# A change to a kernel

A Trainium2 kernel in raw Bass. Each change is traced through the code before it is run; then its result is given, and at the end why.

## The inputs

From the reference program:

~~~python
D_MODEL = 1024
BATCH = 1
SEQ = 1024
DEPTH = 1
ML_WIDTH = D_MODEL // 2
ML_HEADS = 4
ML_HEAD_DIM = ML_WIDTH // ML_HEADS
ML_CHUNK = 128
G_WIDTH = D_MODEL // 4
G_HEADS = 4
G_HEAD_DIM = G_WIDTH // G_HEADS
G_CHUNK = 128
C_WIDTH = D_MODEL // 4
C_GROUPS = 4
CONV_WIDTH = 31
MIX_WIDTH = ML_WIDTH + G_WIDTH + C_WIDTH
P_IN = 4 * ML_WIDTH + 2 * ML_HEADS + 2 * G_WIDTH + 2 * C_WIDTH
N_EXPERTS = 16
N_GROUPS = 4
EXPERTS_PER_GROUP = N_EXPERTS // N_GROUPS
TOP_K = 2
D_EXPERT = D_MODEL // 2
DEEPNORM_ALPHA = (2.0 * DEPTH) ** 0.25
DEEPNORM_BETA = (8.0 * DEPTH) ** -0.25
LN_EPS = 1e-5
kernel_name = "hybrid_mlstm_gmlp_conv_groupmoe_deepnorm"
~~~

The reference program's inputs, by name, type and shape:

~~~text
x: float32 [1, 1024, 1024]
w_in: float32 [1, 1024, 3080]
b_in: float32 [1, 3080]
mlstm_norm_w: float32 [1, 512]
gmlp_norm_w: float32 [1, 256]
gmlp_norm_b: float32 [1, 256]
gmlp_ws: float32 [1, 4, 128, 128]
gmlp_bs: float32 [1, 4, 128]
conv_w: float32 [1, 31, 256]
conv_b: float32 [1, 256]
conv_norm_w: float32 [1, 256]
conv_norm_b: float32 [1, 256]
w_out: float32 [1, 1024, 1024]
ln1_w: float32 [1, 1024]
ln1_b: float32 [1, 1024]
router_w: float32 [1024, 16]
router_b: float32 [16]
w_gate: float32 [1, 16, 1024, 512]
w_up: float32 [1, 16, 1024, 512]
w_down: float32 [1, 16, 512, 1024]
ln2_w: float32 [1, 1024]
ln2_b: float32 [1, 1024]
~~~

## The kernel

This version passes the check below. Parts that the changes do not touch are left out, as marked.

~~~python
from contextlib import ExitStack
import concourse.bass as bass
import numpy as np
from concourse import mybir
F32 = mybir.dt.float32
F32R = mybir.dt.float32r
I32 = mybir.dt.int32
BF16 = mybir.dt.bfloat16
ALU = mybir.AluOpType
AF = mybir.ActivationFunctionType
AX = mybir.AxisListType
P = 128
# ... lines 13 to 15 left out
T = SEQ // P
# ... lines 17 to 23 left out
NE = 16
# ... lines 25 to 54 left out
def chunk_steps(eng, step, own=None):
# ... lines 56 to 80 left out
    def link(self, ins):
        self.eng.wait_ge(self.sem, self.done(ins))
# ... lines 83 to 87 left out
def hybrid_kernel(nc, x, w_in, b_in, mlstm_norm_w, gmlp_norm_w, gmlp_norm_b, gmlp_ws, gmlp_bs,
# ... lines 89 to 91 left out
    with ctx:
# ... lines 93 to 129 left out
        work = sb("work", [P, NF])
        used = {"a": 0, "b": 0, "c": 0, "d": 0}
        def at(phase, *shape):
            n = int(np.prod(shape))
            o = used[phase]
            used[phase] = o + n
            assert used[phase] <= NF, (phase, used[phase])
            v = work[:, o:o + n]
            if len(shape) == 2:
                v = v.rearrange("p (a b) -> p a b", a=shape[0])
            elif len(shape) == 3:
                v = v.rearrange("p (a b c) -> p a b c", a=shape[0], b=shape[1])
            return v
# ... lines 143 to 149 left out
            o = small_used[0]
            small_used[0] = o + n
            assert o + n <= SMALL, o + n
            v = small[:, o:o + n]
            if len(shape) == 2:
                v = v.rearrange("p (a b) -> p a b", a=shape[0])
            elif len(shape) == 3:
                v = v.rearrange("p (a b c) -> p a b c", a=shape[0], b=shape[1])
            return v
        NC_ = T * HEADS
        uS = sm(NC_)
        w4 = sm(4, NC_)
        logits = sm(T, NE)
        cols = sm(80)
        convw = cols[:, 0:2 * TAPS].rearrange("p (f j) -> p f j", f=2)
        convc = cols[:, 2 * TAPS:2 * TAPS + 6].rearrange("p (i f) -> p i f", i=3)
        bs_col = cols[:, 68:72]
        bq_fm = cols[:, 72:80]
        slot = sm(2, T)
        gatew = sm(2, T)
        st_a = sm(T, 6)
        mv_a = sm(T, 2)
        rs_a = sm(T)
        st_b = sm(HEADS, 6)
        mv_b = sm(HEADS, 2)
        rs_b = sm(HEADS)
        den = sm(HEADS)
        st_c = sm(2, 6)
        mv_c = sm(2)
        rs_c = sm(1)
        mv_f = sm(T, 2)
        rs_f = sm(T)
        shift_f = sm(T)
        rb = sm(NE)
        i_lo = sm(P)
        i_desc = sm(NE)
        i_thr = sm(T - 1)
        i_tok = sm(T)
        tok1 = sb("tile_tokens", [P, 1], I32)[:, :]
        parts = sb("slot_parts", [P, 2, 2, T], I32)
        sloti = sb("slot_index", [P, 2, T], I32)
        tok = sb("token_index", [P, 32], I32)
        ntiles = sb("extra_tiles", [1, 3], I32)
        place = sm(NE // 2)
        b_tm = at("a", 5, 512)
        mlw = at("a", MLW)
        gnw = at("a", 2, GW)
        wsT = at("a", HEADS, P)
        ev = at("a", 4, 512)
        ug = at("a", T, GW)
        gates = at("a", T, 2 * HEADS)
        wsl = ev[:, 2, :].rearrange("p (h n) -> p h n", h=HEADS)
        packed = ev[0:80, 3, 0:P]
        gt = at("a", 10, NC_)
        gT = at("a", 3, P)
        grow = at("a", 5, NC_)
        spare = arena[:, 4096:8192]
        halves = lambda v: v.rearrange("p (h n) -> p h n", h=HEADS)
        XRb = [XR, WR[:, 16384:16384 + 2 * KC * P].rearrange("p (h k n) -> p h k n", h=2, k=KC)]
        def halves(v):
            return v.rearrange("p (h n) -> p h n", h=HEADS)
        kT = at("b", HEADS, P)
        vw = at("b", HEADS, DH + 1)
        num = at("b", HEADS, DH + 1)
        hb0 = at("b", GW)
        nmask = at("b", P)
        used["b"] = 4 * 512
        og0 = at("b", HEADS, DH)
        ha = at("b", HEADS, DH)
        C = at("b", HEADS, DH + 1)
        rw = at("b", KC, NE)
        used["b"] = 5 * 512 + MLW + 2 * GW + HEADS * P
        ln1 = at("b", 2, D)
        kin = [at("b", HEADS, DH), halves(spare[:, 0:MLW])]
        qin = [at("b", HEADS, P), halves(spare[:, MLW:2 * MLW])]
        nm = [at("b", HEADS, P), halves(spare[:, 2 * MLW:3 * MLW])]
        vau = [at("b", HEADS, DH + 1), halves(spare[:, 2304:2304 + HEADS * (DH + 1)])]
        og = [og0, halves(spare[:, 3 * MLW:4 * MLW])]
        hbin = [hb0, spare[:, 4 * MLW:4 * MLW + GW]]
        xin = [rows[:, 0], rows[:, 3]]
# ... lines 230 to 235 stand in the diff
        disp = whole[:, 2 * T * (P + 64):2 * T * (P + 64) + T * NE].rearrange("p (t e) -> p t e", t=T)
        ones_bf = whole[:, 2 * T * (P + 64) + T * NE:2 * T * (P + 64) + T * NE + P]
        stri = whole[:, 2 * T * (P + 64) + T * NE + P:2 * T * (P + 64) + T * NE + 2 * P]
        pairs = at("c", T * NG, 6)
        gsc = at("c", T, NG)
        gsel = at("c", T, NG)
        mx = at("c", T)
        cnt = at("c", 5, NE)
        more_than = at("c", NE, T - 1)
        partf = at("c", 2, 2, T)
        hot_tile = at("c", 2 * T, 32)
        tok_sum = at("c", 64)
        packing = at("c", 2, NE // 2)[0:1]
        packed_sum = at("c", 2)[0:1]
        sil = at("d", DE)
        hid = at("d", DE)
        xe = at("d", D)
        ys = at("d", D)
        ln2 = at("d", 2, D)
        last_rows = at("d", D)
        psum = ctx.enter_context(nc.psum_tensor("banks", [P, 8, 512], F32))
        def bank(i):
            return psum[:, i, :]
        def by_rows(v):
            return v.partition_broadcast(P)
        bias_loads = [(b_tm[:, i, 0:w], by_rows(b_in[0, c:c + w])) for i, (c, w) in
                       enumerate(((C_GATE, 2 * HEADS + GW), (C_GV, GW), (C_K, MLW), (C_V, MLW), (C_O, MLW)))]
        first_bias, small_loads = bias_loads[0], bias_loads[1:]
        small_loads += [(wsl, gmlp_ws[0].rearrange("h t s -> t h s")),
                        (mlw, by_rows(mlstm_norm_w[0])), (gnw[:, 0, :], by_rows(gmlp_norm_w[0])), (gnw[:, 1, :], by_rows(gmlp_norm_b[0])),
                        (packed[0:TAPS, :], conv_w[0, :, 0:P]), (packed[TAPS:2 * TAPS, :], conv_w[0, :, P:CW]),
                        (packed[68:72, :], gmlp_bs[0]),
                        (packed[72:76, :], b_in[0, C_Q:C_Q + MLW].rearrange("(f p) -> f p", p=P)),
                        (packed[76:80, :], b_in[0, C_CA:C_CA + 2 * CW].rearrange("(f p) -> f p", p=P)),
                        (rb, by_rows(router_b))]
        small_loads += [(packed[62 + 2 * i:64 + 2 * i, :], v[0].rearrange("(f p) -> f p", p=P)) for i, v in enumerate((conv_b, conv_norm_w, conv_norm_b))]
        SMALL_LOADS = len(small_loads)
        st_full = [sem(f"stage{i}_loaded") for i in range(UNITS)]
        small_in, bias_in = sem("small_loaded"), sem("first_bias_loaded")
        made = sem("constants_made")
        xt_ready, xt_hi, xt_lo = sem("x_transposed"), sem("x_hi"), sem("x_lo")
        w_hi, w_lo, w_free = sem("weights_hi"), sem("weights_lo"), sem("weights_used")
        proj_done, proj_read = sem("projected"), sem("projection_read")
        act_done = sem("projection_activated")
        og_ready = sem("output_gate_ready")
        ev_out = [sem(f"spill{i}_stored") for i in range(4)]
        dve_own, act_own = sem("dve_own"), sem("act_own")
        ws_ready, ws_read = sem("ws_transposed"), sem("ws_copied")
        gv_stats, gv_rstd, z_ready, z_mixed, hb_ready, hb_out = (
            sem(n) for n in ("gv_stats", "gv_rstd", "z_ready", "z_mixed", "hb_ready", "hb_stored"))
        g_ln, g_logf, g_sums, g_u, g_uT, g_cm, g_back, g_m, g_bc, g_w, g_we, g_wk, g_nmT, g_nm, nm_out = (
            sem(n) for n in ("gate_log", "logf_ready", "gate_sums", "gate_u", "gate_u_transposed",
                             "cummax_ready", "cummax_back", "m_ready", "m_broadcast", "gate_args", "gate_weights",
                             "state_weights", "negM_transposed", "negM_rows", "negM_stored"))
        cv_sum, cv_mid, cv_sq, cv_var, cv_rstd, cv_norm, cv_done = (
            sem(n) for n in ("conv_sums", "conv_centred", "conv_squares", "conv_variance", "conv_rstd",
                             "conv_normed", "conv_branch_done"))
        kq_in, v_in, nm_in, og_hb_in, x_in = (
            [sem(f"{n}_loaded{b}") for b in range(2)] for n in ("kq", "v", "negM", "gate_hb", "x"))
        fin_std, fin_norm = sem("ln2_deviation"), sem("ln2_normed")
        y_summed, taps_done = sem("out_projection_summed"), sem("taps_done")
        ones_col = sem("value_ones_column")
        kT_ps, kT_sb, nm_masked, e_sb, st_ps, pt_sb, ii_ps, inter_sb, num_sb, vw_sb, state_ps, c_sb = (
            sem(n) for n in ("k_transposed", "kT_copied", "negM_masked", "decays_ready", "scores_ready",
                             "weighted_scores_ready", "numerators_ready", "inter_scaled", "numerators_summed",
                             "weighted_v_ready", "state_products_ready", "state_updated"))
        h_stats, h_std, ha_ready, hT_ps, xr_hi, xr_lo, y_half = (
            sem(n) for n in ("head_stats", "head_deviation", "ha_ready", "h_transposed", "h_hi", "h_lo", "out_projected"))
        r_stats, r_std, x1_ready, x1_out, x1T_ps, x1T_sb, lg_ps, lg_read = (
            sem(n) for n in ("ln1_stats", "ln1_deviation", "x1_ready", "x1_stored", "x1_transposed", "x1T_copied",
                             "logits_ready", "logits_read"))
        ln1_in, ln2_in = sem("ln1_rows_loaded"), sem("ln2_rows_loaded")
        rt_exp, dispatch_ready, rank_ps, hot_ready, tok_ps, tok_ready = (
            sem(n) for n in ("router_exp", "dispatch_ready", "ranks_ready", "one_hots_ready", "tokens_summed", "tokens_ready"))
        xw_hi, xw_lo, xw_used = sem("expert_hi"), sem("expert_lo"), sem("expert_units_used")
        idx_ready, xe_in, xeT_ps, xe_hi, xe_lo = (
            sem(n) for n in ("tile_tokens_ready", "rows_gathered", "rows_transposed", "rows_hi", "rows_lo"))
        y_fill = sem("unused_rows_filled")
        gate_ps, up_ps, sil_sb, hid_sb, hidT_ps, hr_hi, hr_lo, y_ps, y_sb, y_out = (
            sem(n) for n in ("gate_ready", "up_ready", "silu_ready", "hidden_ready", "hidden_transposed", "hidden_hi",
                             "hidden_lo", "down_ready", "down_copied", "down_stored"))
        x1_back, y_in, stored = ([sem(f"{n}{i}") for i in range(SETS)] for n in ("x1_reloaded", "expert_rows_gathered", "stored"))
        x1_scaled, fin_stats, fin_rstd, scaled_ready, out_ready = (
            sem(n) for n in ("x1_scaled", "ln2_stats", "ln2_rstd", "ln2_scaled", "result_ready"))
        block = ctx.enter_context(nc.Block())
        waits_passed = sem("waits_passed")
        def wait_apart(eng, signal, count):
            eng.wait_ge(signal, count)
            eng.sem_inc(waits_passed, 1)
        def staged_unit(n):
# ... lines 326 to 349 left out
        def each_tile(eng, regs, body, own=None):
            g_reg, low, high = (eng.alloc_register(f"{regs}_{n}") for n in ("tile", "counts", "later_counts"))
            eng.reg_mov(g_reg, 0)
            for i, reg in enumerate((low, high)):
                eng.reg_mov(reg, eng.value_load(ntiles[0:1, i:i + 1], min_val=0, max_val=WORD))
# ... lines 355 to 379 left out
        def sp_experts(sp):
# ... lines 381 to 388 left out
            tiles = sp.value_load(ntiles[0:1, 2:3], min_val=NE, max_val=TILES_MAX)
            filled = sp.alloc_register("filled")
            sp.reg_mov(filled, 0)
            with sp.Fori(tiles, TILES_MAX + 1) as i:
                j = sp.snap(i, min_val=NE, max_val=TILES_MAX)
                sp.dma_start(y_dram[bass.ds(j * P, P), :].rearrange("p (k n) -> p k n", k=KC),
                             ones[:, :].unsqueeze(1).to_broadcast([P, KC, P])).then_inc(y_fill, 16)
# ... lines 396 to 418 left out
        def pool_experts(pool, own):
# ... lines 420 to 450 left out
            for t in range(T):
# ... lines 452 to 454 left out
                pool.tensor_tensor(final(t, 0), final(t, 0), ln2[:, 1, :], ALU.add).then_inc(out_ready, 1)
        def pe_experts(pe):
# ... lines 457 to 466 left out
            for i in range(2 * T):
                last = pe.matmul(bank(2)[:, 0:64], hot_lo[:, i, :], hot_hi[:, i, :], start=(i == 0), stop=(i == 2 * T - 1))
# ... lines 469 to 512 left out
                    if last_tile and f < FC - 1:
                        last.then_inc(xw_used, 1)
                last.then_inc(y_ps, 1)
            transpose_rows(0)
            each_tile(pe, "pe", body)
        def act_experts(act, own):
            act.wait_ge(lg_read, PRIMED + T)
            act.activation(rt[:, 0], logits, AF.Exp, scale=-1.0).then_inc(rt_exp, 1)
            def split_hi(e, u, before):
                act.wait_ge(st_full[u], (e + (BEFORE[u] + 1)) * 16)
                if before:
                    wait_unit_used(act, u, *before)
                act.activation(unit_split(u, 0), unit_slot(u), AF.Copy).then_inc(xw_hi, 1)
            act.wait_ge(y_half, 2 * T)
            for u in range(8):
                split_hi(0, u, None)
            def rows_hi(j):
                act.wait_ge(xeT_ps, j + 1)
                act.activation(XR[:, 0], psum[:, 4:6, :].rearrange("p a (k n) -> p (a k) n", n=P), AF.Copy).then_inc(xe_hi, 1)
            rows_hi(0)
            for u in range(8, UNITS):
                split_hi(0, u, None)
            def hidden_hi(g, a):
                act.wait_ge(hidT_ps, 2 * g + a + 1)
                act.activation(HR[:, 0, 2 * a:2 * a + 2], bank(hidT_bank[a])[:, 0:DH2].rearrange("p (f n) -> p f n", f=2), AF.Copy).then_inc(hr_hi, 1)
            def body(e, g, last_tile, more):
                def split(*units):
                    if last_tile and more:
                        for u in units:
                            split_hi(e + 1, u, (e, g))
                act.wait_ge(gate_ps, g + 1)
                act.activation(sil, bank(0), AF.Silu).then_inc(sil_sb, 1)
                split(0, 1, 2)
                hidden_hi(g, 0)
                split(3)
                hidden_hi(g, 1)
                act.wait_ge(up_ps, 2 * g + 2)
                rows_hi(g + 1)
                split(4, 5, 6)
                act.wait_ge(y_ps, g + 1)
                act.wait_ge(y_out, PRIMED + g * 16)
                act.activation(ys, psum[:, 2:4, :].rearrange("p a n -> p (a n)"), AF.Copy).then_inc(y_sb, 1)
                act.wait_ge(y_sb, PRIMED + g + 1)
                act.dma_start(y_dram[bass.ds(g * P, P), :], ys).then_inc(y_out, 16)
                split(7, 8, 9, 10, 11)
            each_tile(act, "act", body, own)
            def scale_x1(t):
                act.wait_ge(x1_back[t % SETS], 16 * (t // SETS + 1))
                act.activation(final(t, 2), final(t, 2), AF.Copy, scale=ALPHA).then_inc(x1_scaled, 1)
            scale_x1(0)
            scale_x1(1)
            for t in range(T):
                act.wait_ge(fin_stats, t + 1)
                act.activation(rs_f[:, t:t + 1], mv_f[:, t, 1:2], AF.Sqrt, bias=LN_EPS).then_inc(fin_std, 1)
                if t + 2 < T:
                    scale_x1(t + 2)
                act.wait_ge(fin_rstd, t + 1)
                act.activation(final(t, 1), final(t, 2), AF.Identity, scale=rs_f[:, t:t + 1], bias=shift_f[:, t:t + 1]).then_inc(fin_norm, 1)
        def dve_experts(dve, own):
            def rtv(i):
                return rt[:, i]
            def grp(v):
                return v.rearrange("p t (g e) -> p (t g) e", g=NG)
            def over(v, n):
                return v.unsqueeze(2).to_broadcast([P, T, n])
            dve.tensor_copy(ones_bf, ones[:, :])
            dve.tensor_tensor(stri, tri[:, :], ident[:, :], ALU.subtract)
            dve.wait_ge(rt_exp, 1)
            dve.wait_ge(small_in, 16 * SMALL_LOADS)
            own.link(dve.tensor_scalar(rtv(0), rtv(0), 1.0, None, ALU.add))
            own.link(dve.reciprocal(rtv(0), rtv(0)))
            own.link(dve.tensor_tensor(rtv(1), rtv(0), rb.unsqueeze(1).to_broadcast([P, T, NE]), ALU.add))
            v = grp(rtv(1))
            dve.tensor_tensor(pairs[:, :, 0:3], v[:, :, 0:3], v[:, :, 1:4], ALU.add)
            dve.tensor_tensor(pairs[:, :, 3:5], v[:, :, 0:2], v[:, :, 2:4], ALU.add)
            own.link(dve.tensor_tensor(pairs[:, :, 5:6], v[:, :, 0:1], v[:, :, 3:4], ALU.add))
            own.link(dve.tensor_reduce(gsc.rearrange("p t g -> p (t g)"), pairs, AX.X, ALU.max))
            def first_max(dst, src, desc, n):
                own.link(dve.tensor_reduce(mx, src, AX.X, ALU.max))
                own.link(dve.tensor_tensor(dst, src, over(mx, n), ALU.is_equal))
# ... lines 593 to 598 stand in the diff
            own.link(dve.tensor_scalar(gsel, gsel, 1.0, -NEG, ALU.subtract, ALU.mult))
            own.link(dve.tensor_tensor(grp(rtv(2)), grp(rtv(2)), gflat.unsqueeze(2).to_broadcast([P, T * NG, EG]), ALU.add))
            first_max(rtv(3), rtv(2), i_desc, NE)
            own.link(dve.scalar_tensor_tensor(rtv(2), rtv(3), -3.0e38, rtv(2), ALU.mult, ALU.add))
            first_max(rtv(4), rtv(2), i_desc, NE)
            dve.tensor_tensor(disp, rtv(3), rtv(4), ALU.add).then_inc(dispatch_ready, 1)
            dve.wait_ge(rank_ps, 1)
            own.link(dve.tensor_copy(cnt[:, 0, :], bank(1)[:, 0:NE]))
# ... lines 607 to 626 stand in the diff
            own.link(dve.tensor_copy(partf, parts[:, :, :, :]))
            dve.tensor_tensor(hot_lo, i_lo.unsqueeze(1).to_broadcast([P, 2 * T, P]),
                              partf[:, 0].rearrange("p a t -> p (a t)").unsqueeze(2).to_broadcast([P, 2 * T, P]), ALU.is_equal)
            own.link(dve.tensor_tensor(hot_tile, i_lo[:, 0:32].unsqueeze(1).to_broadcast([P, 2 * T, 32]),
                                       partf[:, 1].rearrange("p a t -> p (a t)").unsqueeze(2).to_broadcast([P, 2 * T, 32]), ALU.is_equal))
            dve.tensor_scalar(hot_hi[:, :, 0:32], hot_tile, i_tok[:, 0:1], None, ALU.mult)
# ... lines 633 to 644 stand in the diff
            def split_lo(e, u):
                dve.wait_ge(xw_hi, e * UNITS + u + 1)
                dve.tensor_tensor(unit_split(u, 1), unit_slot(u), unit_split(u, 0).bitcast(F32), ALU.subtract).then_inc(xw_lo, 1)
            def rows_lo(j):
                dve.wait_ge(xe_hi, j + 1)
                dve.tensor_tensor(XR[:, 1], psum[:, 4:6, :].rearrange("p a (k n) -> p (a k) n", n=P), XR[:, 0].bitcast(F32),
                                  ALU.subtract).then_inc(xe_lo, 1)
            for u in range(6):
                split_lo(0, u)
            rows_lo(0)
            for u in range(6, UNITS):
                split_lo(0, u)
            def hidden(g, a):
                half = slice(a * DH2, (a + 1) * DH2)
                dve.wait_ge(up_ps, 2 * g + a + 1)
                dve.wait_ge(sil_sb, g + 1)
                dve.tensor_tensor(hid[:, half], sil[:, half], bank(up_bank[a])[:, 0:DH2], ALU.mult).then_inc(hid_sb, 1)
            def hidden_lo(g, a):
                dve.wait_ge(hr_hi, 2 * g + a + 1)
                dve.tensor_tensor(HR[:, 1, 2 * a:2 * a + 2], bank(hidT_bank[a])[:, 0:DH2].rearrange("p (f n) -> p f n", f=2),
                                  HR[:, 0, 2 * a:2 * a + 2].bitcast(F32), ALU.subtract).then_inc(hr_lo, 1)
            def body(e, g, last_tile, more):
                def split(*units):
                    if last_tile and more:
                        for u in units:
                            split_lo(e + 1, u)
                split(0)
                hidden(g, 0)
                split(1, 2)
                hidden_lo(g, 0)
                hidden(g, 1)
                split(3)
                hidden_lo(g, 1)
                rows_lo(g + 1)
                split(4, 5, 6, 7, 8, 9, 10, 11)
            each_tile(dve, "dve", body, own)
            def gated(t, i):
                xr = final(t, 2)
                return dve.scalar_tensor_tensor(xr, final(t, i), gatew[:, i, t:t + 1], xr, ALU.mult, ALU.add)
            for t in range(T + 1):
                if t < T:
                    dve.wait_ge(x1_scaled, t + 1)
                    dve.wait_ge(y_in[t % SETS], 32 * (t // SETS + 1))
                    first = own.done(gated(t, 0))
                if t > 0:
                    r = rs_f[:, t - 1:t]
                    dve.wait_ge(fin_std, t)
                    own.link(dve.reciprocal(r, r))
                    dve.scalar_tensor_tensor(shift_f[:, t - 1:t], mv_f[:, t - 1, 0:1], -1.0, r, ALU.mult, ALU.mult).then_inc(fin_rstd, 1)
                if t < T:
                    dve.wait_ge(dve_own, first)
                    own.link(gated(t, 1))
                    for i in range(2):
                        last = dve.bn_stats(st_c[:, i, :], final(t, 2)[:, i * 512:(i + 1) * 512])
                    wait_apart(dve, dve_own, own.done(last))
                    dve.bn_aggr(mv_f[:, t, :], st_c).then_inc(fin_stats, 1)
                if t == 1:
                    dve.wait_ge(ln2_in, 32)
                if t > 0:
                    dve.wait_ge(fin_norm, t)
                    dve.tensor_tensor(final(t - 1, 0), final(t - 1, 1), ln2[:, 0, :], ALU.mult).then_inc(scaled_ready, 1)
        @block.sync
        def _(sp):
            def load_x_tile(t):
                sp.dma_start(stage[:, t, :], x_tiles[t]).then_inc(st_full[t], 16)
            load_x_tile(0)
            n = 0
            for c0, width in GROUPS:
                for u in range(4):
                    if 4 <= n < 12:
                        sp.wait_ge(xt_ready, n % 8 + 1)
                    elif n >= 12:
                        sp.wait_ge(w_lo, n - 8 + 1)
                    sp.dma_start(staged_unit(n)[:, 0:2 * width].rearrange("p (k n) -> p k n", k=2),
                                 win_v[:, 2 * u:2 * u + 2, c0:c0 + width]).then_inc(st_full[staged_slot(n)], 16)
                    n += 1
                if n == 4:
                    for t in range(1, T):
                        load_x_tile(t)
            for k in range(KC):
# ... lines 725 to 779 left out
        def _(pool):
# ... lines 781 to 789 left out
            for i in range(NE // 2):
                pool.memset(place[:, i:i + 1], float(T ** i))
# ... lines 792 to 796 left out
            for dst, src in small_loads:
                pool.dma_start(dst, src).then_inc(small_in, 16)
# ... lines 799 to 801 left out
            def mask(ch):
                v = nm[ch.b]
                pool.wait_ge(nm_in[ch.b], 16 * ch.r + 16)
                pool.tensor_tensor(v, v, nmask.unsqueeze(1).to_broadcast([P, HEADS, P]), ALU.add).then_inc(nm_masked, 1)
            def weigh_v(ch):
# ... lines 807 to 810 left out
                pool.tensor_tensor(vw, vau[b], w4[:, 0, bass.ds(ch.c * HEADS, HEADS)].unsqueeze(2).to_broadcast([P, HEADS, DH + 1]),
                                   ALU.mult).then_inc(vw_sb, 1)
            s = 0
            for g in range(3, 7):
                for j in range(JOBS):
# ... lines 816 to 819 left out
                    if g == 3:
                        dst = q_dram[:, j // 2, (j % 2) * 512:(j % 2) * 512 + 512]
                    else:
                        dst = (k_dram, v_dram, og_dram)[g - 4][j * P:(j + 1) * P, :]
                    pool.dma_start(dst, ev[:, s % 4, :]).then_inc(ev_out[s % 4], 16)
# ... lines 825 to 1038 left out
        def _(act):
# ... lines 1040 to 1126 left out
            def deviation(dst, var, eps, stats, count, signal):
                act.wait_ge(stats, count)
                act.activation(dst, var, AF.Sqrt, bias=eps).then_inc(signal, 1)
# ... lines 1130 to 1175 left out
        def _(dve):
# ... lines 1177 to 1199 left out
            for g in range(2):
                for t in range(T):
# ... lines 1202 to 1207 left out
                    if g == 0:
                        o = 2 * HEADS
                        dve.tensor_tensor(gates[:, t, :], bank(t % 4)[:, 0:o], b_tm[:, 0, 0:o], ALU.add)
                    if n >= 2:
                        dve.wait_ge(act_done, n - 1)
                    dve.tensor_tensor(ev[:, t % 2, 0:GW], bank(t % 4)[:, o:o + GW], b_tm[:, g, o:o + GW], ALU.add).then_inc(proj_read, 1)
# ... lines 1214 to 1229 left out
            def gate_sums():
# ... lines 1231 to 1234 left out
                dve.tensor_tensor(gt[:, 6, :], gt[:, 4, :], uS, ALU.add).then_inc(g_u, 1)
            for j in range(JOBS):
# ... lines 1237 to 1242 left out
                if f >= 2:
                    dve.tensor_scalar(acc[:, f - 2, half * 512:half * 512 + 512], bank(j % 4), bq_fm[:, 4 + f:5 + f], None,
                                      ALU.add).then_inc(proj_read, 1)
                else:
                    dve.wait_ge(act_done, 2 * T + 4)
                    dve.scalar_tensor_tensor(cpad[:, f, TAPS - 1 + half * 512:TAPS - 1 + half * 512 + 512], bank(j % 4),
                                             bq_fm[:, 4 + f:5 + f], acc[:, f, half * 512:half * 512 + 512],
                                             ALU.add, ALU.mult).then_inc(proj_read, 1)
# ... lines 1251 to 1254 left out
            def tap(i):
                for f in range(2):
                    if i == 0:
                        last = dve.tensor_scalar(acc[:, f, :], cpad[:, f, 0:SEQ], convw[:, f, 0:1], convc[:, 0, f:f + 1], ALU.mult, ALU.add)
                    else:
                        last = dve.scalar_tensor_tensor(acc[:, f, :], cpad[:, f, i:i + SEQ], convw[:, f, i:i + 1], acc[:, f, :],
                                                        ALU.mult, ALU.add)
# ... lines 1262 to 1264 left out
            def z_norm():
                dve.wait_ge(gv_rstd, 1)
                for t in range(T):
                    last = dve.tensor_scalar(gvs[:, t, :], gvs[:, t, :], mv_a[:, t, 0:1], rs_a[:, t:t + 1], ALU.subtract, ALU.mult)
                own.link(last)
                own.link(dve.tensor_tensor(gvs, gvs, gnw[:, 0:1, :].to_broadcast([P, T, GW]), ALU.mult))
                dve.tensor_tensor(gvs, gvs, gnw[:, 1:2, :].to_broadcast([P, T, GW]), ALU.add).then_inc(z_ready, 1)
            def cummax():
                dve.wait_ge(g_uT, 1)
                own.link(dve.tensor_tensor_scan(gT[0:NC_, 0, :], gT[0:NC_, 2, :], bank(5)[0:NC_, 128:256], -3.0e38, ALU.add, ALU.max))
                dve.tensor_reduce(gT[0:NC_, 1, 0:1], bank(5)[0:NC_, 256:384], AX.X, ALU.max).then_inc(g_cm, 1)
            def m_scan():
# ... lines 1277 to 1280 left out
                for h in range(HEADS):
                    last = dve.tensor_tensor_scan(grow[0:1, 1, h:NC_:HEADS], gt[0:1, 4, h:NC_:HEADS], grow[0:1, 0, h:NC_:HEADS], 0.0,
                                                  ALU.add, ALU.max)
                own.link(last)
                dve.tensor_copy(grow[0:1, 2, HEADS:NC_], grow[0:1, 1, 0:NC_ - HEADS]).then_inc(g_m, 1)
            def mix_z(h):
                dve.wait_ge(z_mixed, h + 1)
                v = ug[:, :, h * GHD:(h + 1) * GHD]
                dve.scalar_tensor_tensor(v, bank((4, 6, 7, 4)[h]).rearrange("p (t n) -> p t n", t=T), bs_col[:, h:h + 1], v,
                                         ALU.add, ALU.mult).then_inc(hb_ready, 1)
            def gate_args():
# ... lines 1292 to 1295 left out
                own.link(dve.tensor_tensor(gt[:, 5, :], gt[:, 4, :], gt[:, 9, :], ALU.add))
                dve.tensor_tensor(w4[:, 1, :], gt[:, 5, :], gt[:, 8, :], ALU.subtract)
                dve.tensor_tensor(w4[:, 2, :], gt[:, 9, :], gt[:, 7, :], ALU.subtract)
                dve.scalar_tensor_tensor(w4[:, 3, :], gt[:, 3, :], -1.0, gt[:, 7, :], ALU.mult, ALU.subtract)
                dve.tensor_scalar(gt[:, 0, :], gt[:, 7, :], -1.0, None, ALU.mult).then_inc(g_w, 1)
            def weigh_og(j):
                s = j % 4
                dve.wait_ge(act_done, 2 * T + 4 + j + 1)
                dve.tensor_tensor(ev[:, s, :], ev[:, s, :], mlw, ALU.mult).then_inc(og_ready, 1)
            cvr = gvs.rearrange("p t n -> p (t n)").rearrange("p (f n) -> p f n", f=2)
            s, taps = 0, 1
            for g in range(3, 7):
                for j in range(JOBS):
# ... lines 1309 to 1315 left out
                    if g == 3:
                        dve.tensor_scalar(ev[:, s % 4, :], bank(j % 4), bq_fm[:, j // 2:j // 2 + 1], None, ALU.add).then_inc(proj_read, 1)
                    else:
                        dve.tensor_tensor(ev[:, s % 4, :], bank(j % 4), b_tm[:, g - 2, :], ALU.add).then_inc(proj_read, 1)
# ... lines 1320 to 1340 left out
                    if g == 6 and j == 3:
                        dve.wait_ge(g_we, 1)
                        dve.tensor_scalar(w4[:, 0, :], w4[:, 0, :], KSCALE, None, ALU.mult).then_inc(g_wk, 1)
                    if g == 6 and j >= 1:
                        weigh_og(j - 1)
                    if g == 6 and j == 2:
                        dve.wait_ge(cv_sum, 1)
                        for f in range(2):
                            last = dve.scalar_tensor_tensor(acc[:, f, :], psum[:, 6:8, :].rearrange("p a n -> p (a n)"), -1.0 / CW,
                                                            acc[:, f, :], ALU.mult, ALU.add)
                        last.then_inc(cv_mid, 1)
                    if g == 6 and j == 6:
                        dve.wait_ge(cv_rstd, 1)
                        for f in range(2):
                            last = dve.tensor_tensor(acc[:, f, :], acc[:, f, :], cvr[:, 0, :], ALU.mult)
# ... lines 1356 to 1362 left out
            def weigh_scores(ch):
# ... lines 1364 to 1366 left out
                dve.scalar_tensor_tensor(v, bank(1).rearrange("p (h n) -> p h n", h=HEADS), KSCALE, v, ALU.mult, ALU.mult).then_inc(pt_sb, 1)
            def residual1(ch, half):
# ... lines 1369 to 1371 left out
                dve.scalar_tensor_tensor(v, v, ALPHA, bank(6 + half), ALU.mult, ALU.add).then_inc(y_summed, 1)
# ... lines 1373 to 1378 left out
            def norm1(ch):
# ... lines 1380 to 1382 left out
                own.link(dve.tensor_scalar(v, v, mv_c[:, 0:1], rs_c, ALU.subtract, ALU.mult))
            def scale1(ch):
                v = xin[ch.b]
                dve.wait_ge(ln1_in, 48)
                own.link(dve.tensor_tensor(v, v, ln1[:, 0, :], ALU.mult))
                dve.wait_ge(x1_out, PRIMED + 16 * ch.c)
                dve.wait_ge(x1T_ps, PRIMED + ch.c)
                dve.tensor_tensor(x1s, v, ln1[:, 1, :], ALU.add).then_inc(x1_ready, 1)
            def sum_numerators(ch):
                dve.wait_ge(inter_sb, ch.c + 1)
                for i in range(2):
                    v = num[:, 2 * i:2 * i + 2, :]
                    last = dve.tensor_tensor(v, psum[:, 2 + i, 0:2 * (DH + 1)].rearrange("p (h n) -> p h n", h=2), v, ALU.add)
                last.then_inc(num_sb, 1)
            def update_state(ch):
                dve.wait_ge(state_ps, ch.c + 1)
                for h in range(HEADS):
                    o = (h % 2) * (DH + 1)
                    last = dve.scalar_tensor_tensor(C[:, h, :], C[:, h, :], w4[:, 1, bass.ds(ch.c * HEADS + h, 1)],
                                                    psum[:, 4 + h // 2, o:o + DH + 1], ALU.mult, ALU.add)
                last.then_inc(c_sb, 1)
            def divide(ch):
                dve.wait_ge(num_sb, ch.c + 1)
                d = num[:, :, DH:DH + 1]
                own.link(dve.scalar_tensor_tensor(den.unsqueeze(2), d, -1.0, d, ALU.mult, ALU.max))
# ... lines 1408 to 1411 left out
                own.link(dve.tensor_tensor(ha, num[:, :, 0:DH], den.unsqueeze(2).to_broadcast([P, HEADS, DH]), ALU.mult))
# ... lines 1413 to 1418 left out
            def finish_h(ch):
                dve.wait_ge(h_std, ch.c + 1)
                own.link(dve.reciprocal(rs_b, rs_b))
                for h in range(HEADS):
                    last = dve.tensor_scalar(ha[:, h, :], ha[:, h, :], mv_b[:, h, 0:1], rs_b[:, h:h + 1], ALU.subtract, ALU.mult)
                own.link(last)
                dve.wait_ge(og_hb_in[ch.b], 32 * ch.r + 32)
                dve.tensor_tensor(ha, ha, og[ch.b], ALU.mult).then_inc(ha_ready, 1)
            def read_logits(ch):
                dve.wait_ge(lg_ps, PRIMED + ch.c + 1)
                dve.tensor_copy(logits[:, bass.ds(ch.c, 1), :], bank(2)[:, 0:NE].unsqueeze(1)).then_inc(lg_read, 1)
# ... lines 1430 to 1488 left out
~~~

## The check

Each version is built for the chip and then run in the instruction-level simulator with its race detector on. The run must end, and the outputs must be finite and agree with the reference within bounds. A version can fail by a data race, a semaphore race, a deadlock, NaN or inf, wrong values, a read of memory that it has not written, or a refusal by the build. The simulator fills memory that was never written with NaN and refuses most reads of bytes that still belong to an earlier tile.

## Change 1, to the kernel above

~~~diff
--- before.py
+++ after.py
@@ -230,6 +230,7 @@
         x1s, x1T = rows[:, 1], rows[:, 2]
         rt = work[:, 0:5 * T * NE].rearrange("p (i t e) -> p i t e", i=5, t=T)
         used["c"] = 5 * T * NE
+        both = at("c", 2, T * NE)
         whole = arena[:, 12352:14400].bitcast(BF16)
         hot_lo = whole[:, 0:2 * T * P].rearrange("p (i n) -> p i n", n=P)
         hot_hi = whole[:, 2 * T * P:2 * T * (P + 64)].rearrange("p (i n) -> p i n", n=64)
@@ -593,6 +594,10 @@
                 own.link(dve.tensor_tensor(dst, dst, desc.unsqueeze(1).to_broadcast([P, T, n]), ALU.mult))
                 own.link(dve.tensor_reduce(mx, dst, AX.X, ALU.max))
                 own.link(dve.tensor_tensor(dst, dst, over(mx, n), ALU.is_equal))
+            def of_both(dst, i):
+                own.link(dve.tensor_tensor(both, rt[:, 3:5].rearrange("p a t e -> p a (t e)"),
+                                           rt[:, i:i + 1].rearrange("p a t e -> p a (t e)").to_broadcast([P, 2, T * NE]), ALU.mult))
+                own.link(dve.tensor_reduce(dst.rearrange("p a t -> p (a t)"), both.rearrange("p a (t e) -> p (a t) e", t=T), AX.X, ALU.add))
             first_max(gsel, gsc, i_desc[:, NE - NG:NE], NG)
             gflat = gsel.rearrange("p t g -> p (t g)")
             own.link(dve.tensor_tensor(grp(rtv(2)), grp(rtv(1)), gflat.unsqueeze(2).to_broadcast([P, T * NG, EG]), ALU.mult))
@@ -607,20 +612,13 @@
             own.link(dve.tensor_tensor(more_than, cnt[:, 0:1, :].rearrange("p a e -> p (a e)").unsqueeze(2).to_broadcast([P, NE, T - 1]),
                                        i_thr.unsqueeze(1).to_broadcast([P, NE, T - 1]), ALU.is_gt))
             own.link(dve.tensor_reduce(cnt[:, 1, :], more_than, AX.X, ALU.add))
-            own.link(dve.tensor_tensor(packing, cnt[0:1, 1, :].rearrange("p (a e) -> p a e", a=2), place[0:1].unsqueeze(1).to_broadcast([1, 2, NE // 2]), ALU.mult))
-            own.link(dve.tensor_reduce(packed_sum, packing, AX.X, ALU.add))
-            dve.tensor_copy(ntiles[0:1, 0:2], packed_sum)
             own.link(dve.tensor_scalar(cnt[:, 2, :], cnt[:, 1, :], 1.0, float(P), ALU.add, ALU.mult))
-            dve.memset(cnt[:, 4, :], 0.0)
-            own.link(dve.memset(hot_lo[:, 0, :], 0.0))
+            own.link(dve.memset(cnt[:, 4, :], 0.0))
             own.link(dve.tensor_tensor_scan(cnt[:, 3, :], cnt[:, 2, :], cnt[:, 4, :], 0.0, ALU.add, ALU.add))
-            dve.tensor_scalar(ntiles[0:1, 2:3], cnt[0:1, 3, NE - 1:NE], 1.0 / P, None, ALU.mult)
             own.link(dve.tensor_tensor(cnt[:, 4, :], cnt[:, 3, :], cnt[:, 2, :], ALU.subtract))
             own.link(dve.tensor_tensor(rtv(1), bank(0)[:, 0:T * NE].rearrange("p (t e) -> p t e", t=T),
                                        cnt[:, 4:5, :].to_broadcast([P, T, NE]), ALU.add))
-            for i in range(2):
-                own.link(dve.tensor_tensor(rtv(2), rtv(3 + i), rtv(1), ALU.mult))
-                own.link(dve.tensor_reduce(slot[:, i, :], rtv(2), AX.X, ALU.add))
+            of_both(slot, 1)
             own.link(dve.tensor_copy(sloti[:, :, :], slot))
             own.link(dve.tensor_scalar(parts[:, 0], sloti[:, :, :], P - 1, None, ALU.bitwise_and))
             own.link(dve.tensor_scalar(parts[:, 1], sloti[:, :, :], 7, None, ALU.logical_shift_right))
@@ -633,12 +631,15 @@
             for i in range(2):
                 last = dve.tensor_tensor(hot_hi[:, i * T:(i + 1) * T, 32:64], hot_tile[:, i * T:(i + 1) * T, :], over(i_lo[:, 0:T], 32), ALU.mult)
             last.then_inc(hot_ready, 1)
+            own.link(dve.tensor_tensor(packing, cnt[0:1, 1, :].rearrange("p (a e) -> p a e", a=2),
+                                       place[0:1].unsqueeze(1).to_broadcast([1, 2, NE // 2]), ALU.mult))
+            own.link(dve.tensor_reduce(packed_sum, packing, AX.X, ALU.add))
+            dve.tensor_copy(ntiles[0:1, 0:2], packed_sum)
+            dve.tensor_scalar(ntiles[0:1, 2:3], cnt[0:1, 3, NE - 1:NE], 1.0 / P, None, ALU.mult)
             dve.wait_ge(tok_ps, 1)
             own.link(dve.tensor_copy(tok_sum, bank(2)[:, 0:64]))
             dve.scalar_tensor_tensor(tok[:, :], tok_sum[:, 32:64], float(P), tok_sum[:, 0:32], ALU.mult, ALU.add).then_inc(tok_ready, 1)
-            for i in range(2):
-                own.link(dve.tensor_tensor(rtv(2), rtv(3 + i), rtv(0), ALU.mult))
-                own.link(dve.tensor_reduce(gatew[:, i, :], rtv(2), AX.X, ALU.add))
+            of_both(gatew, 0)
             own.link(dve.tensor_tensor(mx, gatew[:, 0, :], gatew[:, 1, :], ALU.add))
             own.link(dve.reciprocal(mx, mx))
             own.link(dve.tensor_tensor(gatew, gatew, mx.unsqueeze(1).to_broadcast([P, 2, T]), ALU.mult))
~~~

### Trace

1. The hunks, in order.
   - Hunk 1: `both = at("c", 2, T * NE)`, 256 floats, goes in front of `pairs`, so every later "c" view moves up by 256.
   - Hunk 2: new helper `of_both`, which multiplies `rt[:, 3:5]` by one broadcast `rt` plane into `both`, then reduces into `dst`.
   - Hunk 3: the `packing`, `packed_sum` and `ntiles` work leaves. The memset of `hot_lo[:, 0, :]` goes, and the memset of `cnt[:, 4, :]` gains an own link. The slot loop becomes `of_both(slot, 1)`.
   - Hunk 4: the `ntiles` work arrives after `hot_ready`. The gate loop becomes `of_both(gatew, 0)`.

2. The layout of "c" before the change, in floats per partition, with T=8, NE=16, NG=4. `rt` takes 0..640, `pairs` 640..832, `gsc` 832..864, `gsel` 864..896, `mx` 896..904, `cnt` 904..984, `more_than` 984..1096, `partf` 1096..1128, `hot_tile` 1128..1640, `tok_sum` 1640..1704, `packing` 1704..1720, `packed_sum` 1720..1722.
   After the change, `both` takes 640..896, `pairs` 896..1088, `gsc` 1088..1120, `gsel` 1120..1152, `mx` 1152..1160, `cnt` 1160..1240, `more_than` 1240..1352, `partf` 1352..1384, `hot_tile` 1384..1896, `tok_sum` 1896..1960, `packing` 1960..1976, `packed_sum` 1976..1978. The "d" views reach 6144 in the passing kernel, so NF is large enough and the assert holds.

3. Does the raised "c" region meet live "b" data? From 0, `kT` has 512, `vw` 516 to 1028, `num` 516 to 1544, `hb0` 256 to 1800, `nmask` 128 to 1928. The newly covered range 1722..1978 touches the end of `hb0` and `nmask`, and the hole before `og0` at 2048. The c work starts after `dve.wait_ge(rt_exp, 1)`, and ACT issues that after `lg_read` reaches its T-th count. Chunk 7's logits depend on its masked `nm` and on its `ha`, so the last Pool read of `nmask` and the use of `hb0` in the out projection are behind it. This suspicion closes on that chain.

4. Are the shapes of `of_both` right? `rt[:, 3:5]` gives [P, 2, 128]. `rt[:, i:i + 1]` gives [P, 1, 128], broadcast to [P, 2, 128]. `both` is [P, 2, 128]. The reduce reads `both` as [P, 16, 16] and writes [P, 16]; `slot` and `gatew` are contiguous `sm(2, T)`. At a=0, t=7 the input starts at float 112 of `both`, and at a=1, t=0 at 128, so the merged step of 16 is uniform. All are fp32 in SBUF, which VectorE takes. For a=0 the result is the sum over e of rtv(3)*rtv(i), for a=1 that of rtv(4)*rtv(i), as in the old loop.

5. Are its inputs intact? `of_both(slot, 1)` reads rtv(1), written just before under `own.link`. `of_both(gatew, 0)` reads rtv(0), last written by the linked reciprocal, and planes 3 and 4 from `first_max`. rtv(2) is no longer overwritten and nobody reads it later in the printed lines. The product and the reduce both carry `own.link`, so the same-engine read-after-write that the Trainium skill warns of on its VectorE page is waited for.

6. Does the removed memset of `hot_lo[:, 0, :]` leave unwritten bytes? The later `dve.tensor_tensor(hot_lo, ...)` writes all 16 planes. The scan reads `cnt[:, 4, :]` behind the memset's own link. Nothing breaks here.

7. Is `ntiles` still written before its readers? The two writers now sit before `dve.wait_ge(tok_ps, 1)`. The next instruction, `tensor_copy(tok_sum, ...)`, is linked, and `tok_ready` follows. VectorE is strict FIFO, so a reader gated by `tok_ready` is behind both writes. `packing` reads `cnt[0:1, 1, :]`, which nothing overwrites after the reduce; the later operations use planes 2, 3 and 4. The waits in front of `value_load` in `each_tile` and `sp_experts` are in left-out lines, so a reader gated by an earlier signal cannot be excluded.

8. Now the other phase over the same tensor. `used` starts "d" at 0, and no printed line resets it before `sil = at("d", DE)`. With DE=512, `sil` is 0..512, `hid` 512..1024, `xe` 1024..2048, `ys` 2048..3072. Which "c" views are still used by DVE once expert data starts to arrive?
   - `tok_sum` is last read by the instruction that increments `tok_ready`.
   - `hot_tile`, `partf`, `cnt` and `packing` are done before it.
   - After `tok_ready` come `of_both(gatew, 0)`, using `rt` and `both` below 896, and then three operations on `mx`.

9. Where does `mx` lie? Before, 896..904, inside `hid`, which only DVE writes, later in its own queue. After, 1152..1160, inside `xe` at 1024..2048, columns 128..136 of the gathered row. DVE writes it with `own.link(dve.tensor_tensor(mx, gatew[:, 0, :], gatew[:, 1, :], ALU.add))`, rewrites it by reciprocal and reads it in the last multiply, all after the `tok_ready` increment.

10. Who writes `xe`, and when first? The semaphores `tile_tokens_ready` and `rows_gathered`, the tile `tok1`, and `transpose_rows(0)` in front of PE's loop show that tile 0's rows are gathered as soon as the tokens exist. The Pool lines that issue the gather are left out. The token table is final at `tok_ready`, and the gather needs nothing later from DVE.
    DVE's next published signals are `xw_lo` from `split_lo(0, u)` and `xe_lo` from `rows_lo(0)`. The latter needs `xe_hi`, which needs `xeT_ps`, which needs the gather itself, so the gather cannot wait for it. `xw_lo` concerns weights and has no reason to gate a gather.

11. Does anything order the two? `tok_ready` is issued before the `mx` writes, so its wait covers none of them, and DVE waits on no gather signal between. The DMA into columns 1024..2048 and the VectorE write and read of 1152..1160 are then unordered. The first-byte latency of about 1 us on the gpsimd path, in the Trainium skill's DMA page, might let DVE finish first, but that is timing and no semaphore.

12. Do `sil` and `hid` suffer likewise? ACT writes `sil` after `gate_ps`, which needs the split rows of tile 0, and `rows_lo(0)` is issued by DVE after the linked gate operations. `both` under `hid` meets only DVE's own later writes. These stay ordered.

13. Weighing: the algebra, shapes and moved `ntiles` writes hold on the printed lines. The 256-float shift moves `mx` from the `hid` range into the `xe` range while it is used after `tok_ready`. The race detector is expected to report the gather into `xe` against the `mx` accesses. The remaining doubt is the unseen gather line and its waits.

Verdict before the run: it fails with a data race (chance of passing: 13 in 100).

### Result

The version failed with a data race.

~~~text
RaceCondition: Single-core race (core 0)
WRITE(work) without proper synchronization with prior op WRITE(work) that updates rows_gathered to 16, but this WRITE only waited on rows_gathered >= 0. The prior op is SDMA packets on SWDGE queue 0 (qPoolDynamic) engines 0,1,2,3,4,5,6,7,8,9,10,11,12,13,14,15 (#51 on engine 0).
Prior Instruction I-648 :  PL DMACopy out=[dt.float32@work_set+1024:[[9130, 128], [1, 1024]]] in=[dt.float32@x1_scratch_set:[[1024, 1024], [1, 1024]], dt.int32@tile_tokens_set:[[1, 128], [1, 1]], R[Pool_last_index_646]] queue=qPoolDynamic mode=Copy oob_is_err=True cce_op=AluOpType.bypass single_packet=False ant_dge_precooked=False  update:S[rows_gathered]+=16
Current Instruction I-6277 : DVE TensorTensor wait:S[dve_own]>=R[DVE_tmp_6274] out=[dt.float32@work_set+1152:[[9130, 128], [1, 8]]] in=[dt.float32@small_set+384:[[1136, 128], [1, 8]], dt.float32@small_set+392:[[1136, 128], [1, 8]]] op=AluOpType.add  update:S[dve_own]++1
~~~

## Trying a fix

Steps 9 to 11 found this: I-6277 is the `mx` add at `work` 1152, and I-648 gathers into `xe` from 1024, signalling `rows_gathered`. After `tok_ready`, DVE scratch must end below 1024. Allocating `mx` before `both` puts them at 640..648 and 648..904.

~~~diff
--- before.py
+++ after.py
@@ -231,4 +231,5 @@
         rt = work[:, 0:5 * T * NE].rearrange("p (i t e) -> p i t e", i=5, t=T)
         used["c"] = 5 * T * NE
+        mx = at("c", T)
         both = at("c", 2, T * NE)
         whole = arena[:, 12352:14400].bitcast(BF16)
@@ -241,5 +242,4 @@
         gsc = at("c", T, NG)
         gsel = at("c", T, NG)
-        mx = at("c", T)
         cnt = at("c", 5, NE)
         more_than = at("c", NE, T - 1)
~~~

All scratch used after `tok_ready` now lies below 904, clear of `xe`; `hid` over it is written later by DVE itself. The "c" total stays 1978, and `cnt` and later views keep their places. The remaining risk is the moved `ntiles` writes: a reader behind left-out lines may be gated by an earlier signal than `tok_ready`, which the first race could have hidden. That is less likely than a pass. Chance of passing: 88 in 100.

The patched version passed the check.

The pass confirms that `mx` and `both` are safe below 904 and that the moved `ntiles` writes raise no fault in the check; it was not run on a chip. The patch cures the overlap, adds no wait and gives up nothing. "must end below 1024" is too strict: space past `last_rows`, from 6144, is also clear of `xe`. "`hid` over it" holds from 512 up; `sil`, which ACT writes, covers `rt` below that.

## Why change 1 failed

Views of different phases that share bytes of `work` need an order between the last use of one and the first write of the other. The rule comes from the code and the race report. Before the change `mx` lay at 896..904, inside `hid`, and that address alone protected the gate normalisation.

On a chip the conflict is real: the Trainium skill's DMA page makes the completion semaphore the ordering. A late `mx` write would spoil eight columns of gathered rows, and an early gather would spoil the gates. How often is not run.

The trace in hindsight. The forecast was right, by the true cause. Step 9 decided it, and its offsets hold when recounted. Steps 10 and 11 inferred the gather's gate from semaphore names and the need for tokens, since the Pool lines are left out; the message confirms the missing order. Step 3 (the old "b" data) and step 7 (the readers of `ntiles`) also rested partly on left-out lines. The patched version keeps the same "c" total, ending at 1978, and the same `ntiles` order, and it passed, which settles both doubts for the check.

To carry over. When a view is inserted into a bump-allocated region that another phase reuses, recompute the offset of each later view. Check those first written before the earlier phase's last use of the same bytes, and those still used after the signal that releases the next phase's writers.
